# A change to a kernel

A Trainium2 kernel in raw Bass. Each change is traced through the code before it is run; then its result is given, and at the end why.

## The inputs

From the reference program:

~~~python
D_MODEL = 1024
BATCH = 1
SEQ = 1024
DEPTH = 2
DEC_BATCH = 1
DEC_SEQ = 32
PAST_LEN = 512
CHUNK = 64
Q_BLOCK = 128
D_HEAD = 64
H_A = (D_MODEL // 2) // D_HEAD
B_WIDTH = D_MODEL // 2
G_B = 4
B_CHUNK = 128
H_C = (D_MODEL // 2) // D_HEAD
KV_C = max(1, H_C // 4)
H_IDX = 4
D_IDX = 64
TOPK_MAX = 256
D_D = D_MODEL // 2
CONV_W = 3
D_FF = 4 * D_MODEL
N_EVEN = (DEPTH + 1) // 2
N_ODD = DEPTH // 2
EPS = 1e-6
NEG = -1e30
EVEN_SPLITS = (H_A * D_HEAD, H_A * D_HEAD, H_A * D_HEAD, B_WIDTH, B_WIDTH)
ODD_SPLITS = (H_C * D_HEAD, KV_C * D_HEAD, KV_C * D_HEAD, H_IDX * D_IDX, D_IDX, H_IDX, D_D, D_D, D_D)
EVEN_IN = sum(EVEN_SPLITS)
ODD_IN = sum(ODD_SPLITS)
MIX_OUT = H_A * D_HEAD + B_WIDTH
kernel_name = 'hybrid_streaming_encoder_step'
_drawn_inputs = setup_inputs
def setup_inputs(seed: int = 0) -> dict:
    key = jax.random.key(seed)
    ks = iter(jax.random.split(key, 32))
    def nrm(shape, scale=1.0):
        return jax.random.normal(next(ks), shape, jnp.float32) * scale
    def gain(shape):
        return 1.0 + 0.05 * nrm(shape)
    return {
        'x_prompt': nrm((BATCH, SEQ, D_MODEL)),
        'x_sample': nrm((DEC_BATCH, DEC_SEQ, D_MODEL)),
        'cache_a_k': nrm((N_EVEN, DEC_BATCH, PAST_LEN, H_A, D_HEAD)),
        'cache_a_v': nrm((N_EVEN, DEC_BATCH, PAST_LEN, H_A, D_HEAD)),
        'cache_c_k': nrm((N_ODD, DEC_BATCH, PAST_LEN, KV_C, D_HEAD)),
        'cache_c_v': nrm((N_ODD, DEC_BATCH, PAST_LEN, KV_C, D_HEAD)),
        'cache_c_kidx': nrm((N_ODD, DEC_BATCH, PAST_LEN, D_IDX)),
        'state_d_conv': nrm((N_ODD, DEC_BATCH, CONV_W - 1, D_D)),
        'norm_mix_g': gain((DEPTH, D_MODEL)),
        'norm_ffn_g': gain((DEPTH, D_MODEL)),
        'w_in_even': nrm((N_EVEN, D_MODEL, EVEN_IN), D_MODEL ** -0.5),
        'gq_a': gain((N_EVEN, D_HEAD)),
        'gk_a': gain((N_EVEN, D_HEAD)),
        'g_b': gain((N_EVEN, B_WIDTH)),
        'ws_b': nrm((N_EVEN, G_B, B_CHUNK, B_CHUNK), B_CHUNK ** -0.5),
        'bs_b': gain((N_EVEN, G_B, B_CHUNK)),
        'w_out_even': nrm((N_EVEN, MIX_OUT, D_MODEL), MIX_OUT ** -0.5),
        'w_in_odd': nrm((N_ODD, D_MODEL, ODD_IN), D_MODEL ** -0.5),
        'gq_c': gain((N_ODD, D_HEAD)),
        'gk_c': gain((N_ODD, D_HEAD)),
        'conv_w_d': nrm((N_ODD, CONV_W, D_D), CONV_W ** -0.5),
        'w_out_odd': nrm((N_ODD, MIX_OUT, D_MODEL), MIX_OUT ** -0.5),
        'w_ffn1': nrm((DEPTH, D_MODEL, D_FF), D_MODEL ** -0.5),
        'w_ffn2': nrm((DEPTH, D_FF, D_MODEL), D_FF ** -0.5),
    }
def setup_inputs(seed=0):
    import zlib
    import numpy as np
    out = dict(_drawn_inputs(seed))
    spreads = {}
    factors = {'gq_a': 4.208, 'gq_c': 8.0}
    for name, (base, spread) in spreads.items():
        noise = np.random.default_rng([zlib.crc32(name.encode()), seed]).standard_normal(out[name].shape)
        drawn = base * np.exp(spread * noise) if base else spread * noise
        out[name] = __import__('jax').numpy.asarray(drawn.astype(out[name].dtype))
    for name, factor in factors.items():
        out[name] = (out[name] * factor).astype(out[name].dtype)
    return out
~~~

## The kernel

This version passes the check below. Parts that the changes do not touch are left out, as marked.

~~~python
from contextlib import ExitStack
import concourse.bass as bass
from concourse import mybir
F32 = mybir.dt.float32
F32R = mybir.dt.float32r
BF16 = mybir.dt.bfloat16
I32 = mybir.dt.int32
ALU = mybir.AluOpType
ACT = mybir.ActivationFunctionType
P = 128
D = 1024
KT = D // P
TP, TS = 1024, 32
NT = TP + TS
NTT = 9
NCH, CH = 3, NT // 3
FF = 4096
PAST = 512
# ... lines 19 to 50 left out
SC_S = sum(P * (b + 1) for b in range(2, 8))
def tok(i):
    return i * P, (P if i < 8 else TS)
def build_encoder(nc, dram):
    ctx = ExitStack()
    with ctx:
        base = (nc.sbuf_base + 31) // 32 * 32
        def at(name, offset, shape, dtype=F32):
            return nc.alloc_sbuf_tensor_at(name, shape, dtype, offset=base + offset)
        def sem(name):
            return ctx.enter_context(nc.semaphore(name))
        ZB = NT * 4
        o_z = 0
        o_h = o_z + NZ * ZB
        o_w = o_h + 2 * KT * ZB
        o_e = o_w + 6 * UN * 4
        o_f = o_e + (SC_S + PAST + TS) * 4
        Z = at("Z", o_z, [P, NZ, NT])
        xT = at("xT", o_z, [P, KT, NT])
        hid = at("hid", o_h + 4 * ZB, [P, 2, 2, 2, NT], F32R)
        rbuf = at("rbuf", o_h + 12 * ZB, [P, 2, NT])
        hz = at("hz", o_z + KT * ZB, [P, 6, 2, NT], F32R)
        sqt = at("sqt", o_z + 20 * ZB, [P, NT])
        h = at("h", o_h, [P, KT, 2, NT], F32R)
        stage = at("stage", o_w, [P, 2, UN])
        w_sp = at("w_sp", o_w + 2 * UN * 4, [P, 2, 2, UN], F32R)
        xtok = at("xtok", o_h, [P, NTT, D])
        rstd = at("rstd", o_e, [P, NT])
        ident = at("ident", o_f, [P, P])
        ones = at("ones", o_f + 512, [P, P])
        spread = at("spread", o_f + 1024, [P, P])
        gv = at("gv", o_f + 1536, [P, 64])
        eps = at("eps", o_f + 1792, [P, 1])
        wi = at("wi", o_f + 1824, [P, NTT, 4])
# ... lines 85 to 90 stand in the diff
        vbs = at("vbs", o_e + 13952, [P, 512])
        r_q = Z[:, 20, :]
        r_k = at("r_k", o_e + 5760, [P, NT])
        ktok = at("ktok", o_z + 16 * ZB, [P, 8, 512])
        kts = at("kts", o_e + 9856, [P, 512])
        spread4e = at("spread4e", o_e + 9984, [P, 4, P])
        sg = [at(f"sg{i}", o, [P, 2, QC]) for i, o in enumerate([o_z + EV * ZB + 4096 * i for i in range(4)] + [o_h + 61440])]
        kept = [at(f"kept{i}", o_h + 18432 + 8224 * i, [P, 2, 2 * QC + 3]) for i in range(2)]
        stay = [at(f"stay{i}", o_h + 36864 + 4096 * i, [P, 2, QC]) for i in range(2)]
        wT = [at("wT0", o_z + 20 * ZB, [P, 2, QC]), at("wT1", o_e + 13952, [P, 2, QC])]
        ident_r, dneg_r = (at(n, o_e + 11904 + 512 * i, [P, P], F32R) for i, n in enumerate(("ident_r", "dneg_r")))
        kpt = at("kpt", o_h + 36864, [P, PT, 512])
        kpT = at("kpT", o_h + 45056, [P, 4, PAST])
        vpt = at("vpt", o_h + 53248, [P, PT, 512])
        dneg = at("dneg", o_e + 5248, [P, P])
        wsb = at("wsb", o_e + 5760, [P, 4, P])
        wsT = at("wsT", o_e + 7808, [P, 4, P])
        sgt = at("sgt", o_e + 16000, [P, 4, P])
        bsr = at("bsr", o_e + 9856, [1, 512])
        score = at("score", o_e, [P, SC_S + PAST + TS])
        PS = ctx.enter_context(nc.psum_tensor("PS", [P, 8, 512], F32))
        def psz(j):
            s = 3 * (j % 2)
            return PS[:, s:s + 3, 0:CH]
        def tri3(a):
            return a.rearrange("p (c n) -> p c n", c=NCH)
        spill = nc.dram_tensor("x_spill", [P, KT * NT], F32).ap()
        w_stage = [sem("w_stage0"), sem("w_stage1")]
        w_hi_done = sem("w_hi_done")
        w_split = sem("w_split")
# ... lines 121 to 172 left out
        def gemm_tile(pe, j, slot, nk, wcol, wstep, m, rhs, dj2=0, blk=None, between=None, at_k=5, ks=range(KT)):
# ... lines 174 to 176 left out
            for i, k in enumerate(ks[:nk]):
# ... lines 178 to 181 left out
                for n, (a, b) in enumerate(((0, 0), (0, 1), (1, 0))):
# ... lines 183 to 189 left out
        def gemm_in_unit(pe, u, j, widths=(P, P), du=0, dj2=0, blk=None, rhs=lambda k, b: h[:, k, b, :]):
            pe.wait_ge(w_split, u + 1 + du)
            for t, m in enumerate(widths):
                gemm_tile(pe, j + t, u % 2, KT, t * P, 256, m, rhs, dj2,
                          blk if t == 0 else None)
        def pe_ffn(pe, u0, j0, blkh, c0, times):
# ... lines 196 to 202 left out
            pe.matmul(PS[:, 6, 0:TS], ones[:, :], rstd[:, TP:NT], start=True, stop=True).then_inc(ss_done, 1)
# ... lines 204 to 218 left out
        def act_ffn(act, ch, j0, c0, times):
            for i, (b, c, n) in enumerate(((6, 0, 512), (7, 512, 512), (6, TP, TS))):
# ... lines 221 to 304 left out
        xss = at("xss", o_f + 1824, [P, 2, NTT])
# ... lines 306 to 332 left out
        def dve_x_diag(dve, ch):
            dve.wait_ge(xss_done, NTT + 1)
            ch.link(dve.reciprocal(xss[:, 0, :], xss[:, 1, :]))
            for i in range(NTT):
                dve.tensor_scalar(diag[:, i, :], ident[:, :], xss[:, 0, i:i + 1], None, ALU.mult).then_inc(xd_done, 1)
# ... lines 338 to 346 left out
        def act_n2(act):
# ... lines 348 to 359 left out
            for i, (b, c, n) in enumerate(((6, 0, 512), (7, 512, 512), (6, TP, TS))):
# ... lines 361 to 366 left out
        def dve_n2(dve):
# ... lines 368 to 399 left out
            for i, (a, b) in enumerate(((0, TP), (TP, NT))):
# ... lines 401 to 407 left out
        def pe_n2_tail(pe):
            pe.wait_ge(n2_root, 1)
            pe.matmul(PS[:, 6, 0:TS], ones[:, :], rstd[:, TP:NT], start=True, stop=True).then_inc(n2_sum, 1)
        def act_mix(act, b, slots, done, count, stored, bytes_):
            act.wait_ge(done, count)
            act.wait_ge(stored, bytes_)
            if b == 4:
                act.wait_ge(y_done, 28)
            for k, s in enumerate(slots):
                act.activation(h[:, k, 0, :], Z[:, s, :], ACT.Copy).then_inc(hi_done, 1)
            act.wait_ge(h_ready, 8 * b + 8)
            act.dma_start(xT[:, :, :].rearrange("p k n -> p (k n)"), spill).then_inc(x_back, 16)
        def dve_mix(dve, b, slots):
            for k, s in enumerate(slots):
# ... lines 422 to 438 left out
        def pe_sums(pe, tiles, j, q0):
            pe.wait_ge(set_free[j % 2], j // 2)
            for t, x in enumerate(tiles):
# ... lines 442 to 446 left out
        def dve_spread4(dve, ch, x):
            ch.link(dve.memset(x[:, :, :], 0.0))
            for t in range(4):
                r = slice(32 * t, 32 * t + 32)
# ... lines 451 to 482 left out
        def pe_turn(pe, bank, s, i):
            c0, m = tok(i)
            for t in range(4):
                mm = pe.transpose(PS[0:m, bank, t * P:(t + 1) * P], Z[:, s + t, c0:c0 + m], ident[:, :])
# ... lines 487 to 528 left out
        def pe_ws(pe):
            pe.wait_ge(ws_in, 32)
            pe.wait_ge(vb_read, NTT)
            for g in range(4):
                mm = pe.transpose(PS[:, 6, g * P:(g + 1) * P], wsb[:, g, :], ident[:, :])
# ... lines 534 to 701 left out
        def pe_stick(pe):
# ... lines 703 to 705 left out
            for t in range(4):
                for i in range(PT):
                    mm = pe.transpose(PS[:, 4 + t, i * P:(i + 1) * P], kpt[:, i, t * P:(t + 1) * P], ident[:, :])
# ... lines 709 to 727 left out
        def pe_z(pe, s):
            b, ps, k0, w = STEPS[s]
            z = zps(s)
            for n, p in enumerate(ps):
                for e in range(2):
                    r = slice(64 * e, 64 * e + 64)
# ... lines 734 to 741 left out
        def pe_sample_z(pe, s):
            own = newest(s)
            z = zps(s)
            for p in range(4):
                q = slice(TS * p, TS * p + TS)
                for e in range(2):
                    r = slice(64 * e, 64 * e + 64)
                    if own:
                        pe.matmul(z[q, e, 0:TS], Z[r, EQ + p, TP:NT], Z[r, EK + p, TP:NT],
                                  start=True, stop=True, skip_group_check=True)
                    else:
                        mm = pe.matmul(z[q, e, :], Z[r, EQ + p, TP:NT], kpT[r, p, :],
                                       start=True, stop=True, skip_group_check=True)
            if own:
                for p in range(4):
                    for e in range(2):
                        mm = pe.matmul(z[TS * p:TS * p + TS, e, 0:TS], dneg[0:TS, 0:TS], ident[0:TS, 0:TS],
                                       start=False, stop=True, skip_group_check=True)
            mm.then_inc(a_z, 1)
        def pe_w_turns(pe, s, e):
# ... lines 762 to 765 left out
            for c in range(0, n, P):
                m = min(P, n - c)
                mm = pe.transpose(PS[0:m, 4 + e, c:c + P], sg[s % 5][:, e, c:c + m], ident[:, :])
            mm.then_inc(a_tn[e], 1)
        def pe_w_v(pe, s):
# ... lines 771 to 775 left out
            for n, p in enumerate(ps):
# ... lines 777 to 797 left out
        def dve_stick(dve, ch):
            for x, y in ((ident_r, ident), (dneg_r, dneg)):
# ... lines 800 to 860 left out
        kpTc = r2("kpTc", 33792, [P, 2, PAST])
        vptc = r2("vptc", 37888, [P, PT, P])
        m01 = r2("m01", 44032, [P, 2, 256])
        sel = Z[:, 6:9, 0:D]
        cinp = r2("cinp", 46080, [P, 4, NT + 4])
        st = r2("st", 63040, [P, 4, 72])
        yc = at("yc", o_z + OC * ZB, [P, NT + 2])
        ytap = at("ytap", o_z + (OC + 2) * ZB, [P, NT + 2])
        zslot = lambda name, s, shape: at(name, o_z + s * ZB, shape)
        qi = zslot("qi", 15, [P, 2, NT])
        kiD = zslot("kiD", 13, [P, NT])
        kipt = zslot("kipt", 14, [P, PT, P])
        kipT = at("kipT", o_z + 14 * ZB + 2112, [P, PAST])
        kitok = zslot("kitok", 17, [P, NTT, HD])
        reach = at("reach", o_z + 6 * ZB, [P, SC_S + PAST + TS], BF16)
        pT = [at(f"pT{i}", o, [P, D]) for i, o in enumerate((o_z + 6 * ZB, o_z + 6 * ZB + 4096,
                                                             o_z + OH * ZB, o_z + OH * ZB + 4096))]
        kS = Z[:, 8, :]
        kip_in, kid_in, kid_cp = sem("kip_in"), sem("kid_in"), sem("kid_cp")
        i_tp, i_rd = sem("i_tp"), sem("i_rd")
        i_mm, i_relu, i_acc = sem("i_mm"), sem("i_relu"), sem("i_acc")
        ki_out, out_c = sem("ki_out"), sem("out_c")
        kptc = zslot("kptc", 7, [P, 2, PT, P])
        sel_done = sem("sel_done")
        spread5 = zslot("spread5", 9, [P, 5, P])
        O_SQ = [17, 18, 19, 20, 9]
        r_o = Z[:, 10, :]
        OT = [0, 1, 2, 3, 4, 5, 13, 14, 15, 16, 17, 18, 19, 20, 9, 10, 11, 12]
        OJ = [J_OIN + j for j in (0, 1, 2, 3, 4, 5, 6, 7, 8, 9, 11, 12, 13, 14, 20, 21, 22, 23)]
        cand_set, act_count = sem("cand_set"), sem("act_count")
# ... lines 891 to 896 stand in the diff
        NPAIR = 36
        BLOCKS = [0, 1, 2, 3, 4, 5, 6, 7, 8]
        ROWS = [P] * 6 + [TS]
        SC0 = [SCORE0[b] for b in range(2, 8)] + [SC_S]
        SCN = [P * (b + 1) for b in range(2, 8)] + [PAST + TS]
        ACT_BLOCKS, DVE_BLOCKS = (5, 4, 3), (2, 1, 6, 0)
        def banks(b, n, m):
            return PS[0:m, b:b + 2, :].rearrange("p b n -> p (b n)")[:, 0:n]
        def act_z_evac(act, j0, s0, n, func):
            Zf = Z[:, :, :].rearrange("p s n -> p (s n)")
            with act.Fori(0, n // 2) as i:
                for t in range(2):
                    act.wait_ge(job_done, j0 + t + 1 + i * 2)
                    dst = Zf[:, bass.ds(i * (2 * NT) + (s0 + t) * NT, NT)]
                    act.activation(tri3(dst), psz(j0 + t), func).then_inc(set_free[(j0 + t) % 2], 1)
        def pe_odd_sums(pe):
            pe.wait_ge(set_free[J_OS % 2], J_OS // 2)
            pe.wait_ge(n2_done, 3)
            for c in range(NCH):
                pe.matmul(psz(J_OS)[:, c, :], ones[0:1, :], Z[0:1, s_epsv, c * CH:(c + 1) * CH], start=True, stop=False)
            for t in range(5):
                pe.wait_ge(zsq, 13 + t)
                g = 32 * (t % 4)
                for c in range(NCH):
                    mm = pe.matmul(psz(J_OS)[g:g + 32, c, :], (heads5 if t == 4 else heads)[:, :],
                                   Z[:, O_SQ[t], c * CH:(c + 1) * CH], start=False, stop=(t > 0))
            mm.then_inc(job_done, 1)
        def pe_odd_spread(pe):
            pe.wait_ge(sp4, 2)
            pe.wait_ge(zr, 3)
# ... lines 927 to 932 left out
        def pe_scores(pe):
            for n2 in range(14):
# ... lines 935 to 938 left out
                if bi < 6:
                    b = bi + 2
                    for c in range(0, SCN[bi], 512):
                        w = min(512, SCN[bi] - c)
                        for e in range(2):
                            r = slice(64 * e, 64 * e + 64)
# ... lines 945 to 948 left out
                else:
                    for e in range(2):
                        r = slice(64 * e, 64 * e + 64)
                        pe.matmul(PS[0:TS, b0 + 2 * e, :], qi[r, t, TP:NT], kipT[r, :], start=True, stop=True)
                    for e in range(2):
                        r = slice(64 * e, 64 * e + 64)
                        pe.matmul(PS[0:TS, b0 + 2 * e + 1, 0:TS], qi[r, t, TP:NT], kiD[r, TP:NT],
                                  start=True, stop=True).then_inc(i_mm, 1)
        def pe_odd(pe):
# ... lines 958 to 963 left out
            for i in range(NTT):
                c0, m = tok(i)
                mm = pe.transpose(PS[0:m, 7 - i // 7, (i % 7) * 68:(i % 7 + 1) * 68], Z[0:68, OKI, c0:c0 + m],
                                  ident[0:68, 0:68])
            mm.then_inc(i_tp, 1)
            def kip_turns():
                pe.wait_ge(kip_in, 32)
                pe.wait_ge(i_rd, 6)
                for i in range(PT):
                    mm = pe.transpose(PS[:, 6, i * P:(i + 1) * P], kipt[:, i, :], ident[:, :])
                mm.then_inc(i_tp, 1)
            pe.wait_ge(w_split, U_OIN + 2)
            gemm_tile(pe, J_OI + 2, (U_OIN + 1) % 2, KT, 0, 256, P, hh, between=kip_turns)
            evacuated(pe, J_OI + 1)
            evacuated(pe, J_OI + 2)
            pe.wait_ge(kid_in, 16)
            pe.wait_ge(kid_cp, 1)
            pe.wait_ge(i_rd, 7)
            pe_scores(pe)
            pe.wait_ge(i_acc, 27)
            with pe.Fori(0, 2) as i:
                for s in range(2):
                    gemm_in_unit(pe, U_OIN + 2 + s, J_OIN + 2 * s, du=i * 2, dj2=i * 2)
            gemm_in_unit(pe, U_OIN + 6, J_OIN + 8)
            pe_odd_sums(pe)
            gemm_in_unit(pe, U_OIN + 7, J_OIN + 11)
            gemm_in_unit(pe, U_OIN + 8, J_OIN + 13)
            pe_odd_spread(pe)
            gemm_in_unit(pe, U_OIN + 9, J_OIN + 20)
            gemm_in_unit(pe, U_OIN + 10, J_OIN + 22)
            evacuated(pe, J_OOUT - 1)
            evacuated(pe, J_OOUT - 2)
            for n in range(6):
                s, b0 = (OV, 4) if n < 3 else (OK, -3)
                for t in range(3):
# ... lines 999 to 1014 stand in the diff
                    c0, m = tok(b)
                    if it >= 1:
                        pe.wait_ge(c_m, 2 * it)
                    if b < 8:
                        for c in range(0, (b + 1) * P, 512):
                            w = min(512, (b + 1) * P - c)
                            for e in range(2):
                                keys = Z[:, OK, :] if g == e else kS
                                r = slice(64 * e, 64 * e + 64)
                                mm = pe.matmul(PS[:, 2 * e + c // 512, 0:w], Z[r, OQ + p, c0:c0 + P], keys[r, c:c + w],
                                               start=True, stop=True)
                                if c + w == (b + 1) * P:
                                    mm.then_inc(c_l, 1)
                    else:
                        for e in range(2):
                            r = slice(64 * e, 64 * e + 64)
                            pe.matmul(PS[0:TS, 2 * e, :], Z[r, OQ + p, TP:NT], kpTc[r, 0 if g == e else 1, :],
                                      start=True, stop=True)
                        for e in range(2):
                            keys = Z[:, OK, :] if g == e else kS
                            r = slice(64 * e, 64 * e + 64)
                            pe.matmul(PS[0:TS, 2 * e + 1, 0:TS], Z[r, OQ + p, TP:NT], keys[r, TP:NT],
                                      start=True, stop=True).then_inc(c_l, 1)
                if 0 <= it - 2 < NPAIR:
                    pe_p_turns(pe, 2 * (it - 2))
                if 0 <= it - 3 < NPAIR:
                    pe_pv(pe, it - 3)
                if 0 <= it - 2 < NPAIR:
                    pe_p_turns(pe, 2 * (it - 2) + 1)
            pe.wait_ge(c_at, 9)
            pe_outproj(pe, U_OOUT, J_OOUT, 4)
        def pe_p_turns(pe, t):
# ... lines 1047 to 1050 left out
            if b < 8:
                for kt in range(b + 1):
                    mm = pe.transpose(PS[:, 4 + kt // 4, (kt % 4) * P:(kt % 4 + 1) * P],
                                      Lb[:, t % 6, kt * P:(kt + 1) * P], ident[:, :])
            else:
                for kt in range(5):
                    w = P if kt < 4 else TS
                    mm = pe.transpose(PS[0:w, 4, kt * TS:(kt + 1) * TS],
                                      Lb[0:TS, t % 6, kt * P:kt * P + w], ident[0:TS, 0:TS])
            mm.then_inc(c_t, 1)
        def pe_pv(pe, i):
# ... lines 1062 to 1065 left out
            if p == 0 and q >= 2:
                pe.wait_ge(c_at, q - 1)
# ... lines 1068 to 1082 left out
        def act_odd(act, ch):
# ... lines 1084 to 1092 left out
            def count(n):
                act.wait_ge(cand_set, n + 1)
                for bi in ACT_BLOCKS:
                    r = slice(SC0[bi], SC0[bi] + SCN[bi])
# ... lines 1097 to 1103 left out
                    count(n)
                    n += 1
                if t != 5:
                    j = OJ[t]
                    act.wait_ge(job_done, j + 1)
                    act.activation(tri3(Z[:, OT[t], :]), psz(j), ACT.Copy).then_inc(set_free[j % 2], 1)
                if t < 5:
                    evacuated(act, OJ[t])
                    act.activation(Z[:, O_SQ[t], :], Z[:, OQ + t, :], ACT.Square).then_inc(zsq, 1)
            act.wait_ge(job_done, J_OS + 1)
            act.activation(tri3(r_o), psz(J_OS), ACT.Sqrt).then_inc(set_free[J_OS % 2], 1)
            for n in range(3):
                i = n * 3
                act.wait_ge(c_tp, 4 + n)
                if n < 2:
                    act.activation(ktc[:, i:i + 3, :], PS[:, n, 0:3 * P].rearrange("p (i d) -> p i d", i=3), ACT.Copy).then_inc(c_rd[1], 1)
                else:
                    act.activation(ktc[:, 6:8, :], PS[:, n, 0:2 * P].rearrange("p (i d) -> p i d", i=2), ACT.Copy).then_inc(c_rd[1], 1)
                    act.activation(ktc[0:TS, 8, :], PS[0:TS, n, 2 * P:3 * P], ACT.Copy).then_inc(c_rd[1], 1)
            for n in range(2):
                act.wait_ge(c_tp, 7 + n)
                act.activation(kpTc[:, n, :], PS[:, 7 - 4 * n, :], ACT.Copy).then_inc(c_rd[1], 1)
            for it in range(NPAIR + 2):
                if it >= 2:
                    pt_out(act, 2 * (it - 2))
                if it < NPAIR:
                    m, n = (P, (BLOCKS[it // 4] + 1) * P) if it < 32 else (TS, PAST + TS)
                    for e in range(2):
                        t = 2 * it + e
                        x = Lb[0:m, t % 6, 0:n]
# ... lines 1134 to 1140 stand in the diff
            eng.wait_ge(c_t, t + 1)
            if t >= 4:
                eng.wait_ge(c_pv, t // 2 - 1)
            pieces = ((x[:, 0:(b + 1) * P], banks(4, (b + 1) * P, P)),) if b < 8 else \
                     ((x[0:TS, P:P + TS], PS[0:TS, 4, P:P + TS]), (x[:, 0:P], PS[:, 4, 0:P]))
            for dst, src in pieces:
                ins = eng.activation(dst, src, ACT.Copy) if e == 0 else eng.tensor_copy(dst, src)
            ins.then_inc(c_pt[e], 1)
        def dve_odd(dve, ch):
            def out(j, dst, r, m=P):
                dve.wait_ge(job_done, j + 1)
                dve.tensor_tensor(tri3(dst), psz(j)[0:m], tri3(Z[0:m, r, :]), ALU.mult).then_inc(set_free[j % 2], 1)
            dve.wait_ge(n2_done, 3)
            out(J_OI, Z[0:68, OKI, :], s_r, 68)
            out(J_OI + 1, qi[:, 1, :], s_r)
            dve.wait_ge(i_tp, 1)
            for i0, n, m, b in ((0, 7, P, 7), (7, 1, P, 6), (8, 1, TS, 6)):
                c = (i0 % 7) * 68
                src = PS[0:m, b, c:c + n * 68].rearrange("p (i d) -> p i d", d=68)
                dve.tensor_copy(kitok[0:m, i0:i0 + n, :], src[:, :, 0:HD]).then_inc(i_rd, 1)
                dve.tensor_scalar(wi[0:m, i0:i0 + n, :], src[:, :, HD:68], SC_UP * 4 ** -0.5, None, ALU.mult).then_inc(i_rd, 1)
            dve.wait_ge(i_tp, 2)
            dve.tensor_copy(kipT[:, :], PS[:, 6, :]).then_inc(i_rd, 1)
            out(J_OI + 2, qi[:, 0, :], s_r)
            dve.wait_ge(i_rd, 7)
            for n in range(28):
                bi, hh = n // 4, n % 4
                m = ROWS[bi]
                tile = bi + 2 if bi < 6 else 8
                s = score[0:m, SC0[bi]:SC0[bi] + SCN[bi]]
# ... lines 1171 to 1194 left out
            for n in range(32):
# ... lines 1196 to 1199 left out
                for bi in DVE_BLOCKS:
                    r, m = slice(SC0[bi], SC0[bi] + SCN[bi]), ROWS[bi]
# ... lines 1202 to 1239 left out
            for bi in range(7):
                r, m = slice(SC0[bi], SC0[bi] + SCN[bi]), ROWS[bi]
# ... lines 1242 to 1252 left out
            for t in range(4):
                r = slice(32 * t, 32 * t + 32)
# ... lines 1255 to 1267 left out
                ch.mark(dve.tensor_scalar(room, room, k - n + 0.5, BIG, ALU.add, ALU.mult))
                ch.link(dve.tensor_scalar(eq, s, thr, BIG, ALU.is_equal, ALU.mult))
                ch.link(dve.tensor_tensor_scan(rank, eq, eq, 0.0, ALU.add, ALU.max))
                ch.link(dve.scalar_tensor_tensor(eq, rank, room, eq, ALU.is_le, ALU.mult))
                ins = dve.scalar_tensor_tensor(s, le, -BIG, eq, ALU.mult, ALU.add)
                if bi < 6:
                    ch.link(ins)
                else:
                    ins.then_inc(sel_done, 1)
            select(0)
            select(1)
            out(OJ[12], Z[:, OT[12], :], s_r2)
            select(2)
            out(OJ[13], Z[:, OT[13], :], s_r2)
            dve_scale(dve, OQ, G_QC, J_OR, 4)
            dve_scale(dve, OK, G_KC, J_OR + 4, 1)
            select(3)
            select(4)
            out(OJ[14], Z[:, OT[14], :], s_r)
            select(5)
            out(OJ[15], Z[:, OT[15], :], s_r)
            select(6)
            out(OJ[16], Z[:, OT[16], :], s_r)
            out(OJ[17], Z[:, OT[17], :], s_r)
            dve.wait_ge(sel_done, 1)
            for n in range(3):
                i = n * 3
                dve.wait_ge(c_tp, n + 1)
                if n < 2:
                    dve.tensor_copy(vtc[:, i:i + 3, :], PS[:, 4 + n, 0:3 * P].rearrange("p (i d) -> p i d", i=3)).then_inc(c_rd[0], 1)
# ... lines 1298 to 1303 stand in the diff
            ch.mark(dve.memset(m01[0:64, 1, 192:256], NEG))
            ch.sync()
            for it in range(NPAIR + 4):
                if 1 <= it <= NPAIR:
                    i = it - 1
                    m = P if i < 32 else TS
                    dve.wait_ge(c_e, 2 * i + 2)
                    dve.reciprocal(st[0:m, 2, 2 * i:2 * i + 2], st[0:m, 1, 2 * i:2 * i + 2]).then_inc(c_r, 1)
                if it < NPAIR:
                    b = BLOCKS[it // 4]
                    m, n = (P, (b + 1) * P) if b < 8 else (TS, PAST + TS)
                    mask = m01[:, b, 0:n] if b < 2 else score[0:m, SC0[b - 2]:SC0[b - 2] + n]
                    for e in range(2):
                        t = 2 * it + e
                        dve.wait_ge(c_l, t + 1)
                        if t >= 6:
                            dve.wait_ge(c_t, t - 5)
                        dve.tensor_tensor_reduce(Lb[0:m, t % 6, 0:n], banks(2 * e, n, m), mask, -HD ** -0.5, 3e38,
                                                 ALU.add, ALU.min, st[0:m, 0, t:t + 1]).then_inc(c_m, 1)
                if it == 0:
                    dve.tensor_tensor(cinp[:, :, TP + 4:TP + 4 + TS], Z[:, OC:OC + 4, TP:NT], Z[:, OH:OH + 4, TP:NT],
                                      ALU.mult).then_inc(cv_done, 1)
                if 1 <= it < 5:
                    dve.tensor_tensor(cinp[:, it - 1, 2:2 + TP], Z[:, OC + it - 1, 0:TP], Z[:, OH + it - 1, 0:TP],
# ... lines 1328 to 1333 stand in the diff
                    dve.wait_ge(c_pv, 4 * q + 4)
                    dve.tensor_copy(Z[:, OQ:OQ + 4, c0:c0 + m],
                                    PS[:, 6 + q % 2, :].rearrange("p (k q) -> p k q", k=4)[:, :, 0:m]).then_inc(c_at, 1)
            dve_mix(dve, 4, [0, 1, 2, 3, 9, 10, 11, 12])
            dve_pre_ffn(dve, 3, J_OOUT)
        def pool_odd(pool):
            def conv(n):
                k, n = n // 7, n % 7
                if n or k:
                    pool.wait_ge(y_done, 7 * k + n)
                w = gv[:, G_CW + 4 * ((n + 1) // 2) + k:G_CW + 4 * ((n + 1) // 2) + k + 1] if n < 5 else None
                if n == 0:
                    ins = pool.tensor_scalar(yc[:, :], cinp[:, k, 0:NT + 2], w, 1.0, ALU.mult, ALU.mult)
                elif n in (1, 3):
                    j = (n + 1) // 2
                    ins = pool.tensor_scalar(ytap[:, :], cinp[:, k, j:j + NT + 2], w, 1.0, ALU.mult, ALU.mult)
                elif n in (2, 4):
                    ins = pool.tensor_tensor(yc[:, :], yc[:, :], ytap[:, :], ALU.add)
                else:
                    z0, z1, y0 = (0, TP, 0) if n == 5 else (TP, NT, TP + 2)
                    z = Z[:, OB + k, z0:z1]
                    ins = pool.tensor_tensor(z, z, yc[:, y0:y0 + z1 - z0], ALU.mult)
                ins.then_inc(y_done, 1)
            for i in range(NPAIR):
                m, n = (P, (BLOCKS[i // 4] + 1) * P) if i < 32 else (TS, PAST + TS)
                pool.wait_ge(c_r, i + 1)
                for t in (2 * i, 2 * i + 1):
# ... lines 1361 to 1368 stand in the diff
                    if n == 5:
                        conv(7 * k + 6)
        def sp_odd(sp_, weights):
            w = cols(dram["w_in_odd"][0])
            def unit(n):
                c, width = ODD_UNITS[n]
                weights(U_OIN + n, w[:, :, c:c + width], width)
            unit(0)
            unit(1)
            ki = dram["cache_c_kidx"][0, 0].rearrange("(i p) d -> p i d", p=P)
            sp_.wait_ge(n2_sum, 2)
            for e in range(2):
                sp_.dma_start(kipt[:, :, 64 * e:64 * e + 64], ki).then_inc(kip_in, 16)
            evacuated(sp_, J_OI)
            sp_.dma_start(kiD[64:128, :], Z[0:64, OKI, :]).then_inc(kid_in, 16)
            unit(2)
            unit(3)
            sp_.wait_ge(i_rd, 7)
            sp_.dma_start(dram["new_c_kidx_prompt"][0, 0].rearrange("(i p) d -> p i d", p=P),
                          kitok[:, 0:8, :]).then_inc(ki_out, 16)
            sp_.dma_start(dram["new_c_kidx_sample"][0, 0], kitok[0:TS, 8, :]).then_inc(ki_out, 16)
            for n in range(4, 11):
                unit(n)
            for n in range(2):
                weights(U_OOUT + n, cols(dram["w_out_odd"][0])[:, :, n * 256:(n + 1) * 256])
            sp_.wait_ge(sel_done, 1)
            evacuated(sp_, J_OR + 4)
            sp_.dma_start(kS[64:128, :], Z[0:64, OK, :]).then_inc(ks_in, 16)
            sp_.dma_start(kS[0:64, :], Z[64:128, OK, :]).then_inc(ks_in, 16)
            kc = dram["cache_c_k"][0, 0].rearrange("(i p) g d -> g p i d", p=P)
            for n in range(2):
                for g in range(2):
                    e = g if n == 0 else 1 - g
# ... lines 1402 to 1410 stand in the diff
                sp_.dma_start(dram[name + "_prompt"][0, 0].rearrange("(i p) g d -> p i (g d)", p=P),
# ... lines 1412 to 1422 stand in the diff
        y_tp = sem("y_tp")
        y_rd = [sem("y_dve"), sem("y_act")]
        out_k, out_v = sem("out_k"), sem("out_v")
        block = ctx.enter_context(nc.Block())
        cols = lambda w: w.rearrange("(k p) n -> p k n", p=P)
        rows = lambda w: w.rearrange("(r p) n -> p r n", p=P)
        stage_in = [stage[:, s, :].rearrange("p (k n) -> p k n", k=KT) for s in range(2)]
        stage_dn = [stage[:, s, :].rearrange("p (k n) -> p k n", k=2) for s in range(2)]
        CONSTS = 3
        @block.sync
        def _(sp_):
            xp = dram["x_prompt"][0].rearrange("(i p) d -> i p d", p=P)
            for i in range(NTT):
                src = xp[i] if i < 8 else dram["x_sample"][0]
                sp_.dma_start(xtok[0:tok(i)[1], i, :], src).then_inc(x_in[i], 16)
            loads = [(gv[:, G_FFN:G_FFN + 16], dram["norm_ffn_g"].rearrange("l (k p) -> p (l k)", p=P)),
                     (gv[:, G_VB:G_VB + 4], dram["g_b"].rearrange("a (k p) -> p (a k)", p=P)),
                     (gv[:, G_CW:G_CW + 12], dram["conv_w_d"][0].rearrange("j (k p) -> p (j k)", p=P))]
            for c, name in ((G_QA, "gq_a"), (G_KA, "gk_a"), (G_QC, "gq_c"), (G_KC, "gk_c")):
                for e in range(2):
# ... lines 1443 to 1448 stand in the diff
                    sp_.wait_ge(w_split, u - 1 + du)
                dst = stage_in[s][:, :, 0:width] if src.shape[1] == KT else stage_dn[s]
                sp_.dma_start(dst, src).then_inc(w_stage[s], 16)
            def gate_weights():
                sp_.dma_start(wsb[:, :, :], dram["ws_b"][0].rearrange("g p q -> p g q")).then_inc(ws_in, 16)
                sp_.dma_start(bsr[:, :], dram["bs_b"].rearrange("a g p -> a (g p)")).then_inc(ws_in, 16)
            def ffn_units(u0, w1, w2):
                weights(u0, w1[:, :, 0:256])
                with sp_.Fori(0, NCHUNK - 1) as c:
                    weights(u0 + 1, w1[:, :, bass.ds(c * 256 + 256, 256)], du=c * 2)
                    weights(u0 + 2, w2[:, bass.ds(c * 2, 2), :], du=c * 2)
                weights(u0 + 31, w2[:, 30:32, :])
            for n, c in enumerate(E_COLS[1:], 1):
                weights(U_EIN + n, cols(dram["w_in_even"][0])[:, :, c:c + 256])
                if n == 1:
                    gate_weights()
            weights(U_EOUT, cols(dram["w_out_even"][0])[:, :, 0:256])
            weights(U_EOUT + 1, cols(dram["w_out_even"][0])[:, :, 256:512])
            sp_.wait_ge(vb_read, NTT)
            sp_.dma_start(dram["new_b_v_sample"][0, 0], vbs[0:TS, :]).then_inc(out_vb, 16)
            sp_.wait_ge(job_done, J_EIN + 27)
            sp_.dma_start(kpt[:, :, :], dram["cache_a_k"][0, 0].rearrange("(i p) h d -> p i (h d)", p=P)).then_inc(b_in, 16)
            sp_.dma_start(vpt[:, :, :], dram["cache_a_v"][0, 0].rearrange("(i p) h d -> p i (h d)", p=P)).then_inc(b_in, 16)
            sp_.wait_ge(v_read, NTT)
            sp_.wait_ge(turn_rd[0], 5)
            sp_.wait_ge(turn_rd[1], 4)
            for name, x in (("new_a_v", vtok), ("new_a_k", ktok)):
                so = out_k if x is ktok else out_v
                sp_.dma_start(dram[name + "_prompt"][0, 0].rearrange("(i p) h d -> p i (h d)", p=P),
                              x[:, 0:8, :]).then_inc(so, 16)
                sp_.dma_start(dram[name + "_sample"][0, 0].rearrange("t h d -> t (h d)"),
                              kts[0:TS, :] if x is ktok else x[0:TS, 8, :]).then_inc(so, 16)
            weights(U_EOUT + 2, cols(dram["w_out_even"][0])[:, :, 512:768])
            weights(U_EOUT + 3, cols(dram["w_out_even"][0])[:, :, 768:1024])
            ffn_units(U_F0, cols(dram["w_ffn1"][0]), rows(dram["w_ffn2"][0]))
            sp_odd(sp_, weights)
            ffn_units(U_F1, cols(dram["w_ffn1"][1]), rows(dram["w_ffn2"][1]))
            yp = dram["y_prompt"][0].rearrange("(i p) d -> i p d", p=P)
            for i in range(NTT):
                sp_.wait_ge(y_rd[i % 2], i // 2 + 1)
                out_start(sp_, yp[i] if i < 8 else dram["y_sample"][0], xtok[0:tok(i)[1], i, :])
            sp_.wait_ge(out_k, 32)
# ... lines 1491 to 1497 stand in the diff
            pool.memset(ident[:, :], 0.0).then_inc(pool_step, 1)
            pool.memset(ones[:, :], 1.0).then_inc(pool_step, 1)
            pool.memset(dneg[:, :], NEG).then_inc(pool_step, 1)
            pool.memset(eps[:, :], EPS).then_inc(consts, 1)
            pool.wait_ge(pool_step, 3)
            pool.affine_select(out=ident[:, :], in_=ident[:, :], compare_op=ALU.not_equal, fill=1.0, base=0,
                               pattern=[[-1, P]], channel_multiplier=1).then_inc(consts, 1)
            pool.affine_select(out=dneg[:, :], in_=dneg[:, :], compare_op=ALU.is_ge, fill=0.0, base=0,
                               pattern=[[-1, P]], channel_multiplier=1).then_inc(consts, 1)
            def last_job(u):
                if u < U_EOUT:
                    return J_EIN + E_UNITS[u] + 1
                for u0, j0, n in ((U_EOUT, J_EOUT, 4), (U_OOUT, J_OOUT, 4)):
                    if u0 <= u < u0 + n:
                        return j0 + 2 * (u - u0) + 1
                if U_OIN <= u < U_OOUT:
                    n = u - U_OIN
                    return J_OI + 2 * n + (1 if n in (0, 7, 8) else 6 if n > 8 else 0)
                u0, j0 = (U_F0, J_F0) if u < U_OIN else (U_F1, J_F1)
                n = u - u0
                if n == 0:
                    return j0 + 1
                if n == 31:
                    return j0 + 159
                return j0 + 2 + 10 * ((n - 1) // 2) + (1 if n % 2 else 9)
            def split(u, du=0, ds=0, dj=0):
                s = u % 2
                pool.wait_ge(w_stage[s], 16 * (u // 2 + 1) + ds)
                if u >= 2:
# ... lines 1527 to 1559 left out
        def _(act):
            ch = Chain(act, act_step)
            act.dma_start(gv[:, G_MIX:G_MIX + 16], dram["norm_mix_g"].rearrange("l (k p) -> p (l k)", p=P),
                          allow_slow_non_contiguous=True).then_inc(vmix, 16)
# ... lines 1564 to 1572 left out
            act_mix(act, 1, [0, 1, 2, 3, 12, 13, 14, 15], att_a, 1, out_v, 32)
# ... lines 1574 to 1623 left out
        def _(pe):
            pe.wait_ge(consts, CONSTS)
            for i in range(NTT):
# ... lines 1627 to 1630 left out
                for k in range(KT):
                    mm = pe.transpose(PS[:, 2 * (i % 4) + k // 4, (k % 4) * P:(k % 4) * P + m],
                                      xtok[0:m, i, k * P:(k + 1) * P], ident[0:m, 0:m])
# ... lines 1634 to 1646 left out
            for i in range(NTT):
# ... lines 1648 to 1650 left out
                for k in range(KT):
                    mm = pe.transpose(PS[0:m, 2 * (i % 4) + k // 4, (k % 4) * P:(k % 4 + 1) * P],
                                      xT[:, k, c0:c0 + m], ident[:, :])
                mm.then_inc(y_tp, 1)
_INS = ["x_prompt", "x_sample", "cache_a_k", "cache_a_v", "cache_c_k", "cache_c_v", "cache_c_kidx", "state_d_conv",
        "norm_mix_g", "norm_ffn_g", "w_in_even", "gq_a", "gk_a", "g_b", "ws_b", "bs_b", "w_out_even",
        "w_in_odd", "gq_c", "gk_c", "conv_w_d", "w_out_odd", "w_ffn1", "w_ffn2"]
_OUTS = [("y_prompt", (1, TP, D)), ("y_sample", (1, TS, D)),
         ("new_a_k_prompt", (1, 1, TP, NH, HD)), ("new_a_v_prompt", (1, 1, TP, NH, HD)),
         ("new_a_k_sample", (1, 1, TS, NH, HD)), ("new_a_v_sample", (1, 1, TS, NH, HD)),
         ("new_b_v_sample", (1, 1, TS, 512)),
         ("new_c_k_prompt", (1, 1, TP, 2, HD)), ("new_c_v_prompt", (1, 1, TP, 2, HD)),
         ("new_c_kidx_prompt", (1, 1, TP, HD)),
# ... lines 1664 to 1672 left out
    arrays, dram = {}, {}
# ... lines 1674 to 1676 left out
        dram[name] = nc.dram_tensor(f"in_{name}", a.shape, _mybir.dt.from_np(a.dtype), kind="ExternalInput").ap()
    for name, shape in _OUTS:
        dram[name] = nc.dram_tensor(f"out_{name}", shape, _mybir.dt.float32, kind="ExternalOutput").ap()
# ... lines 1680 to 1682 left out
~~~

## The check

Each version is built for the chip and then run in the instruction-level simulator with its race detector on. The run must end, and the outputs must be finite and agree with the reference within bounds. A version can fail by a data race, a semaphore race, a deadlock, NaN or inf, wrong values, a read of memory that it has not written, or a refusal by the build. The simulator fills memory that was never written with NaN and refuses most reads of bytes that still belong to an earlier tile.

## Change 1, to the kernel above

~~~diff
--- before.py
+++ after.py
@@ -85,6 +85,7 @@
         bs_ = at("bs_", o_f + 1984, [P, 8, 8])
         heads = at("heads", o_f + 2304, [P, 32])
         heads5 = at("heads5", o_f + 2432, [P, 32])
+        crow = at("crow", o_f + 2560, [36, 2, P])
         G_MIX, G_FFN, G_QA, G_KA, G_VB, G_QC, G_KC, G_CW = 0, 16, 32, 33, 34, 38, 39, 40
         vtok = at("vtok", o_h, [P, NTT, 512])
         vbtok = at("vbtok", o_z + EV * ZB, [P, 8, 512])
@@ -891,6 +892,7 @@
         c_tp, c_rd = sem("c_tp"), [sem("c_rd_dve"), sem("c_rd_act")]
         ks_in, cp_in, vp_in, cst_in = sem("ks_in"), sem("cp_in"), sem("vp_in"), sem("cst_in")
         cv_done, y_done = sem("cv_done"), sem("y_done")
+        cv_tp, cv_rd, out_s = sem("cv_tp"), sem("cv_rd"), sem("out_s")
         c_l, c_m, c_e, c_t, c_pv = (sem(x) for x in ("c_logits", "c_max", "c_exp", "c_turned", "c_pv"))
         c_pt = [sem("c_pt_act"), sem("c_pt_dve")]
         c_r, c_n, c_at = sem("c_recip"), sem("c_norm"), sem("c_at")
@@ -999,16 +1001,26 @@
                     i = (n % 3) * 3 + t
                     c0, m = tok(i)
                     mm = pe.transpose(PS[0:m, b0 + n, t * P:(t + 1) * P], Z[:, s, c0:c0 + m], ident[:, :])
+                if n == 2:
+                    pe.wait_ge(cst_in, 16)
+                    for j in range(2):
+                        mm = pe.transpose(PS[:, 6, 3 * P + 4 * j:3 * P + 4 * j + 4], crow[0:4, j, :], ident[0:4, 0:4])
                 mm.then_inc(c_tp, 1)
             pe.wait_ge(cp_in, 64)
             for n in range(2):
                 for i in range(PT):
                     mm = pe.transpose(PS[:, 7 - 4 * n, i * P:(i + 1) * P], kptc[:, n, i, :], ident[:, :])
                 mm.then_inc(c_tp, 1)
-            pe.wait_ge(c_rd[0], 4)
+            pe.wait_ge(c_rd[0], 5)
             pe.wait_ge(c_rd[1], 6)
             pe.wait_ge(ks_in, 32)
             for it in range(NPAIR + 3):
+                if it == 8:
+                    pe.wait_ge(cv_done, 6)
+                    for n, c in enumerate((NT + 2, TP)):
+                        for j in range(2):
+                            mm = pe.transpose(PS[0:4, 1, (2 * n + j) * P:(2 * n + j + 1) * P], cinp[:, :, c + j], ident[:, :])
+                        mm.then_inc(cv_tp, 1)
                 if it < NPAIR:
                     b, p = BLOCKS[it // 4], it % 4
                     g = p // 2
@@ -1134,7 +1146,7 @@
                         act.wait_ge(c_m, t + 1)
                         act.activation(x, x, ACT.Exp, scale=-1.0, bias=st[0:m, 0, t:t + 1],
                                        accum_out=st[0:m, 1, t:t + 1]).then_inc(c_e, 1)
-            act_mix(act, 4, [0, 1, 2, 3, 9, 10, 11, 12], c_at, 9, out_c, 128)
+            act_mix(act, 4, [0, 1, 2, 3, 9, 10, 11, 12], c_at, 9, out_c, 64)
         def pt_out(eng, t):
             b, e = BLOCKS[t // 8], t % 2
             x = pT[t % 4]
@@ -1298,6 +1310,8 @@
                 else:
                     dve.tensor_copy(vtc[:, 6:8, :], PS[:, 4 + n, 0:2 * P].rearrange("p (i d) -> p i d", i=2)).then_inc(c_rd[0], 1)
                     dve.tensor_copy(vtc[0:TS, 8, :], PS[0:TS, 4 + n, 2 * P:3 * P]).then_inc(c_rd[0], 1)
+                    dve.tensor_copy(cinp[:, :, TP + 2:TP + 4].rearrange("p k j -> p j k"),
+                                    PS[:, 6, 3 * P:3 * P + 8].rearrange("p (j k) -> p j k", j=2)).then_inc(c_rd[0], 1)
             dve.memset(cinp[:, :, 0:2], 0.0).then_inc(cv_done, 1)
             ch.link(dve.memset(m01[:, :, :], 0.0))
             ch.mark(dve.memset(m01[0:64, 0, 64:128], NEG))
@@ -1328,6 +1342,11 @@
                                       ALU.mult).then_inc(cv_done, 1)
                 if 2 <= it < NPAIR + 2:
                     pt_out(dve, 2 * (it - 2) + 1)
+                if it == 9:
+                    for n in range(2):
+                        dve.wait_ge(cv_tp, n + 1)
+                        r = slice(32 * n, 32 * n + 4)
+                        dve.tensor_copy(crow[r, :, :], PS[0:4, 1, 2 * n * P:2 * (n + 1) * P].rearrange("p (j n) -> p j n", j=2)).then_inc(cv_rd, 1)
                 if it >= 7 and it % 4 == 3:
                     q = it // 4 - 1
                     c0, m = tok(BLOCKS[q])
@@ -1361,8 +1380,8 @@
                     x = Lb[0:m, t % 6, 0:n]
                     pool.tensor_scalar(x, x, st[0:m, 2, t:t + 1], 1.0, ALU.mult, ALU.mult).then_inc(c_n, 1)
                 if i == 8:
-                    pool.wait_ge(cst_in, 32)
                     pool.wait_ge(cv_done, 6)
+                    pool.wait_ge(c_rd[0], 5)
                 if 8 <= i < 32:
                     k, n = (i - 8) // 6, (i - 8) % 6
                     conv(7 * k + n)
@@ -1402,9 +1421,6 @@
                     sp_.dma_start(kptc[:, n, :, 64 * e:64 * e + 64], kc[g]).then_inc(cp_in, 16)
             sp_.wait_ge(job_done, J_OOUT)
             sp_.dma_start(vptc[:, :, :], dram["cache_c_v"][0, 0].rearrange("(i p) g d -> p i (g d)", p=P)).then_inc(vp_in, 16)
-            for j in range(2):
-                sp_.dma_start(cinp[:, :, TP + 2 + j], dram["state_d_conv"][0, 0, j].rearrange("(k p) -> p k", p=P),
-                              allow_slow_non_contiguous=True).then_inc(cst_in, 16)
             sp_.wait_ge(c_rd[0], 4)
             sp_.wait_ge(c_rd[1], 4)
             for name, x in (("new_c_v", vtc), ("new_c_k", ktc)):
@@ -1412,11 +1428,10 @@
                               x[:, 0:8, :]).then_inc(out_c, 16)
                 sp_.dma_start(dram[name + "_sample"][0, 0].rearrange("t g d -> t (g d)"),
                               x[0:TS, 8, :]).then_inc(out_c, 16)
-            sp_.wait_ge(cv_done, 6)
-            for name, c in (("prompt", TP), ("sample", NT + 2)):
-                for j in range(2):
-                    sp_.dma_start(dram["new_d_conv_" + name][0, 0, j].rearrange("(k p) -> p k", p=P),
-                                  cinp[:, :, c + j], allow_slow_non_contiguous=True).then_inc(out_c, 16)
+            sp_.wait_ge(cv_rd, 2)
+            for n, name in enumerate(("sample", "prompt")):
+                sp_.dma_start(dram["new_d_conv_" + name][0, 0].rearrange("j (k p) -> k j p", p=P),
+                              crow[32 * n:32 * n + 4, :, :]).then_inc(out_s, 16)
             for n in range(2, 4):
                 weights(U_OOUT + n, cols(dram["w_out_odd"][0])[:, :, n * 256:(n + 1) * 256])
         out_vb = sem("out_vb")
@@ -1443,6 +1458,7 @@
                     loads.append((gv[64 * e:64 * e + 64, c:c + 1], dram[name].rearrange("a d -> d a")))
             for dst, src in loads:
                 sp_.dma_start(dst, src, allow_slow_non_contiguous=True).then_inc(vecs, 16)
+            sp_.dma_start(crow[0:4, :, :], dram["state_d_conv"][0, 0].rearrange("j (k p) -> k j p", p=P)).then_inc(cst_in, 16)
             def weights(u, src, width=256, du=0):
                 s = u % 2
                 if u >= 2:
@@ -1491,7 +1507,8 @@
             sp_.wait_ge(out_v, 32)
             sp_.wait_ge(out_vb, 16)
             sp_.wait_ge(ki_out, 32)
-            sp_.wait_ge(out_c, 128)
+            sp_.wait_ge(out_c, 64)
+            sp_.wait_ge(out_s, 32)
             sp_.wait_ge(out_dma, 16 * outs[0])
         @block.gpsimd
         def _(pool):
~~~

### Trace

1. Hunks in order.
- `crow`: new SBUF tensor at `o_f + 2560`, 36 partitions, 2×128 fp32 = 1024 bytes per partition.
- New semaphores `cv_tp`, `cv_rd`, `out_s`.
- PE: for `n == 2`, two transposes of `crow[0:4]` into bank 6 columns 384..391; `c_rd[0]` wait 4→5; at `it == 8`, four transposes of `cinp` columns into bank 1.
- ACT: `act_mix` waits `out_c` 64 instead of 128.
- DVE: one copy from bank 6 into `cinp[:, :, TP+2:TP+4]` (fifth `c_rd[0]`); at `it == 9`, two copies from bank 1 into `crow`.
- Pool: `cst_in` 32 becomes `c_rd[0]` 5.
- SP: the `cinp` state loads go; the conv stores read `crow` after `cv_rd` 2 and increment `out_s`; `crow` is loaded early; final waits become `out_c` 64 and `out_s` 32.

2. Does `crow` fit and overlap nothing? ZB = 1056·4 = 4224. Slot 20 is used, so NZ is taken as 21: Z = 88704. h = 16·4224 = 67584. UN = 8·256 = 2048, so the weights take 49152. The score region is (4224+512+32)·4 = 19072. `o_f` is then 224512, and `crow` ends at 224512+3584 = 228096. The 224 KiB partition is 229376, leaving 1280 bytes for `base`. The old end was 227072, already above 208 KiB, so the 16 KiB scratch cannot be charged here. `nc.sbuf_base` is not printed, so a small risk remains. Printed neighbours are `bs_` to 2240, `heads` to 2432 and `heads5` to 2560, with no overlap. The place of `diag` is left out.

3. State load and layout. SP loads `crow[0:4, :, :]` from `"j (k p) -> k j p"`, so `crow[k,j,p] = state[j, 128k+p]`, shapes [4,2,128], inner run contiguous. PE waits `cst_in` 16, the full count of this single DMA. Transposing `crow[0:4, j, :]` with `ident[0:4, 0:4]` gives [128,4] at column 384+4j. The DVE view `"p (j k) -> p j k"` against `cinp[...]` seen as `p j k` puts `state[j,128k+p]` at `cinp[p,k,TP+2+j]`, the layout of the removed loads. All 128 partitions of the eight columns are written before they are read.

4. Bank 6. For `n == 2`, `b0 + n` = 6 and the earlier transposes use columns 0..383. `c_tp` is now incremented by the last crow transpose; the Trainium skill on TensorE states that matmuls complete in program order, so `c_tp` 3 covers all of bank 6. Could DVE read bank 6 while PE goes on writing it? PE next writes banks 0, 1, 2, then 7 and 3. Bank 6 returns only with PV, behind `pe.wait_ge(c_rd[0], 5)`. `c_rd[0]` counts 1+1+2+1 = 5, so that wait covers the new copy and can be met.

5. When is `cinp` free for the new DVE write? The old DMA waited for `job_done` J_OOUT. The copy waits for `c_tp` 3, which PE issues after all odd input gemms and both `evacuated(pe, ...)` waits, so reads of `h` are over. The adjacent `memset(cinp[:, :, 0:2])` rests on the same point. Columns TP+2 and TP+3 are disjoint from the memset, the prompt product (2..TP+1) and the sample product (from TP+4). Closed.

6. PE at `it == 8`. `cv_done` gets 1 from the memset, 1 at DVE `it == 0`, and one for each of `it` 1..4: 6 in all. DVE `it == 4` needs only logits that PE issued by `it == 4`, so there is no cycle. `cinp[:, :, c+j]` is [128,4]; the output is `PS[0:4, 1, ...]`, 128 columns. NT+2 and NT+3 hold sample tokens 30 and 31; TP and TP+1 hold prompt tokens 1022 and 1023. All were written by `cv_done` 6.

7. Is bank 1 free? Its previous content, the K transposes for n = 4, is read by ACT under `c_rd[1]`, and PE waited for 6 (2+2+2). Logits at `it` 8..11 have b = 2, 384 columns; at 12..15 b = 3, exactly 512 columns: banks 0 and 2 only. DVE's `banks(2 * e, n, m)` likewise stops at 512. P turns use banks 4 and 5, PV uses 6 and 7. Bank 1 is next written at `it == 16` (b = 4), after `c_m` 32, which DVE reaches at its `it == 15`, past the copies of `it == 9`. Closed.

8. Collision between the first crow copy and the second transposes? The copy for n = 0 waits only for `cv_tp` 1, while PE could still be writing columns 256..511 of the same bank and quadrant. The Trainium skill on PSUM makes such a pair an error even at disjoint columns. Yet the block stands after the `it < NPAIR` part of DVE `it == 9`, which waits `c_l` up to 20. Those increments belong to PE `it == 9` matmuls, issued after all four transposes, and PE completes in order. Both `cv_tp` counts have therefore landed before the first copy. The suspicion fails.

9. The DVE copies. `r` is 0:4 and 32:36; the source is `PS[0:4]`, [4,2,128]. Output starts lie on quadrant boundaries, and there is one PSUM input, so the two-SBUF-input hang condition is absent. `n` and `r` are overwritten, but the rest of `it == 9` does not use `n`, and the `it % 4 == 3` branch is not taken. Overwriting `crow[0:4]` follows PE's read through `c_tp` 3, and that read follows the load through `cst_in`.

10. Pool. `conv` first reads `cinp` at i = 8, after `cv_done` 6 and `c_rd[0]` 5; both come from DVE and cover the prompt, state and sample columns. The Pool waits hold no new dependency on SP.

11. SP stores. `cv_rd` 2 arrives at DVE `it == 9`; DVE up to there needs PE, ACT and Pool, none of which needs the later U_OOUT+2 weights. `crow[32n + k, j, p]` is `cinp[p,k,c+j]`; n = 0 is sample on both sides, n = 1 prompt on both. The DRAM view [4,2,128] matches.

12. Reuse and counts. `out_c` now gets 2·2·16 = 64, matching ACT and the final wait; `out_s` gets 32. Dropping the conv stores from `act_mix` is sound: they read `crow`, which nothing overwrites afterwards. PE's `cinp` reads at `it == 8` precede `c_at` 9 through `c_pv`, and Pool's reads end with `y_done` 28. SP's `c_rd[0]` 4 still covers both `vtc` copies, because DVE is FIFO.

13. Weighing. No fault follows from the printed lines. The riskiest access is the DVE read of bank 1 after `cv_tp` 1, closed by `dve.wait_ge(c_l, t + 1)` earlier in the same trip. What remains is the unseen `nc.sbuf_base` against 1280 bytes and the left-out allocations. The forecast is a pass.

Verdict before the run: it passes the check (chance of passing: 85 in 100).

### Result

The version passed the check.

## Why change 1 passed

A near version failed with a semaphore race:

~~~text
SemaphoreRace: Activation (I-2379) waits for semaphore $188 out_c >= 64, which can be met by SP (I-264) (incremented it to 16), SP (I-265) (incremented it to 32), SP (I-266) (incremented it to 48), SP (I-267) (incremented it to 64) and also by SP (I-266) (incremented it to 48), SP (I-267) (incremented it to 64), SP (I-269) (incremented it to 80), SP (I-270) (incremented it to 96): on hardware the wait may pass after either.
~~~

From that version to this one:

~~~diff
--- before.py
+++ after.py
@@ -893,5 +893,5 @@
         ks_in, cp_in, vp_in, cst_in = sem("ks_in"), sem("cp_in"), sem("vp_in"), sem("cst_in")
         cv_done, y_done = sem("cv_done"), sem("y_done")
-        cv_tp, cv_rd = sem("cv_tp"), sem("cv_rd")
+        cv_tp, cv_rd, out_s = sem("cv_tp"), sem("cv_rd"), sem("out_s")
         c_l, c_m, c_e, c_t, c_pv = (sem(x) for x in ("c_logits", "c_max", "c_exp", "c_turned", "c_pv"))
         c_pt = [sem("c_pt_act"), sem("c_pt_dve")]
@@ -1432,5 +1432,5 @@
             for n, name in enumerate(("sample", "prompt")):
                 sp_.dma_start(dram["new_d_conv_" + name][0, 0].rearrange("j (k p) -> k j p", p=P),
-                              crow[32 * n:32 * n + 4, :, :]).then_inc(out_c, 16)
+                              crow[32 * n:32 * n + 4, :, :]).then_inc(out_s, 16)
             for n in range(2, 4):
                 weights(U_OOUT + n, cols(dram["w_out_odd"][0])[:, :, n * 256:(n + 1) * 256])
@@ -1508,5 +1508,6 @@
             sp_.wait_ge(out_vb, 16)
             sp_.wait_ge(ki_out, 32)
-            sp_.wait_ge(out_c, 96)
+            sp_.wait_ge(out_c, 64)
+            sp_.wait_ge(out_s, 32)
             sp_.wait_ge(out_dma, 16 * outs[0])
         @block.gpsimd
~~~

The easiest place to break was ACT's shortened wait. `act_mix(..., out_c, 64)` must pass only when the four K/V stores, 4 × 16 = 64, have finished. The two `crow` stores are issued on the same SP queue and can be in flight with them.

The line that keeps it right is `crow[32 * n:32 * n + 4, :, :]).then_inc(out_s, 16)`. It puts those stores on their own semaphore, so `out_c` can reach 64 only when all four K/V stores are complete. SP's closing waits, `out_c` 64 and `out_s` 32, cover both groups.

The near version incremented `out_c` there too, for a total of 96. Its message says that the wait for 64 can be met by I-264 to I-267, or by I-266, I-267, I-269 and I-270. The last two are likely the `crow` stores, so two K/V stores could still be unfinished.

The rule comes from the message and from the Trainium skill's DMA page: the writes of DMAs in flight are not ordered, and sharing a semaphore lets a later one fill the count. The kernel before the change waited for 128, the full sum of its eight stores, so only all of them could meet it.

The trace in hindsight. The forecast was right. Step 12 decided the printed risk: its counts, `out_c` 64 and `out_s` 32, are correct, but it never says why two semaphores are needed, which is the point the near version shows.

Step 12 is false in "both `vtc` copies": there are four, since the n = 2 trip makes two, which is why the count is 4. Step 6 is false in "needs only logits": by `it == 4` DVE also waits for `c_e` 8 from ACT and, through `dve.wait_ge(c_t, t - 5)`, for `c_t` 4. PE issues the turns behind `c_t` 4 by its `it == 3`, before the new wait at `it == 8`, so the conclusion of no cycle stands.

Step 2 rested on left-out lines, with NZ "taken as 21", an assumed UN and an unprinted `nc.sbuf_base`. The pass settles that this version builds with that space; it says nothing of the chip.

To carry over. When an early wait is lowered to cover only some of the DMAs on a semaphore, check that no other DMA that can be in flight together with the counted ones increments the same semaphore; if one can, give the later group its own, or order it after the wait or after the counted increments.
